# A change to a kernel

A Trainium2 kernel in Tile. Each change is traced through the code before it is run; then its result is given, and at the end why.

## The inputs

From the reference program:

~~~python
D_MODEL = 1024
BATCH = 1
SEQ = 512
DEPTH = 2
DEC_BATCH = 8
DEC_SEQ = 4
PAST_LEN = 4096
PAGE_SIZE = 128
N_META = 16
N_AB = (DEPTH + 1) // 2
N_C = DEPTH // 2
GLA_HEADS = 4
GLA_DK = D_MODEL // 4
GLA_DV = D_MODEL // 2
GLA_HK = GLA_DK // GLA_HEADS
GLA_HV = GLA_DV // GLA_HEADS
GLA_GATE_RANK = 16
GLA_GATE_NORM = 16.0
GLA_CHUNK = 16
GLA_COLS = 2 * GLA_DK + 2 * GLA_DV + GLA_GATE_RANK
RWKV_DIM = D_MODEL // 2
RWKV_HEAD = 64
RWKV_HEADS = RWKV_DIM // RWKV_HEAD
RWKV_DECAY_RANK = 64
RWKV_A_RANK = 64
RWKV_GATE_RANK = 128
RWKV_COLS = 3 * RWKV_DIM + RWKV_DECAY_RANK + RWKV_A_RANK + RWKV_GATE_RANK
RWKV_GN_EPS = 64e-5
AB_COLS = GLA_COLS + RWKV_COLS
AB_OUT = GLA_DV + RWKV_DIM
GDN_HEADS = 8
GDN_HEAD = 128
GDN_DIM = GDN_HEADS * GDN_HEAD
GDN_CONV = 4
GDN_CHUNK = 64
C_COLS = 4 * GDN_DIM + 2 * GDN_HEADS
D_FF = 2816
FFN_CONV = 3
LN_EPS = 1e-5
NORM_EPS = 1e-6
DEEPNORM_ALPHA = (2.0 * DEPTH) ** 0.25
DEEPNORM_BETA = (8.0 * DEPTH) ** -0.25
~~~

The reference program's inputs, by name, type and shape:

~~~text
x_prompt: float32 [1, 512, 1024]
x_sample: float32 [8, 4, 1024]
state_gla: float32 [1, 8, 4, 64, 128]
state_rwkv: float32 [1, 8, 8, 64, 64]
state_rwkv_shift: float32 [1, 8, 1024]
state_gdn: float32 [1, 8, 8, 128, 128]
state_gdn_conv: float32 [1, 8, 3, 3072]
state_ffn_conv: float32 [2, 8, 2, 2816]
meta_tokens: float32 [16, 1024]
w_in_ab: float32 [1, 1024, 3344]
gla_gate_w2: float32 [1, 16, 256]
gla_gate_b: float32 [1, 256]
gla_norm_g: float32 [1, 512]
rwkv_mu: float32 [1, 1792]
rwkv_w0: float32 [1, 512]
rwkv_w2: float32 [1, 64, 512]
rwkv_a0: float32 [1, 512]
rwkv_a2: float32 [1, 64, 512]
rwkv_g2: float32 [1, 128, 512]
rwkv_k_k: float32 [1, 512]
rwkv_k_a: float32 [1, 512]
rwkv_r_k: float32 [1, 8, 64]
rwkv_ln_g: float32 [1, 512]
rwkv_ln_b: float32 [1, 512]
w_out_ab: float32 [1, 1024, 1024]
w_in_c: float32 [1, 1024, 4112]
gdn_conv_w: float32 [1, 4, 3072]
gdn_A_log: float32 [1, 8]
gdn_dt_bias: float32 [1, 8]
gdn_norm_g: float32 [1, 128]
w_out_c: float32 [1, 1024, 1024]
w_up: float32 [2, 1024, 5632]
ffn_conv_w: float32 [2, 3, 2816]
ffn_conv_b: float32 [2, 2816]
w_down: float32 [2, 2816, 1024]
ln_mix_g: float32 [2, 1024]
ln_mix_b: float32 [2, 1024]
ln_ffn_g: float32 [2, 1024]
ln_ffn_b: float32 [2, 1024]
~~~

## The kernel

This version passes the check below. Parts that the changes do not touch are left out, as marked.

~~~python
import math
from itertools import chain
from contextlib import ExitStack, contextmanager
import numpy as np
import concourse.bass as bass
import concourse.tile as tile
from concourse import mybir
CFG = {'FE': 0, 'NA': 8, 'R0': 0.35, 'R1': 0.8, 'O0': 1000, 'O1': 600, 'RO': 0, 'R2': 0.3, 'R3': 0.3, 'O2': 1500, 'O3': 1500, 'NW': 2, 'CV': 1, 'LC': 0, 'GS': 0, 'XM': 1, 'ST': 0, 'WV': 0, 'SO': 0, 'RS': 0, 'FP': 0, 'P0': 2, 'P1': 2, 'PC': 1, 'PE': 1}
cfg = lambda n, d: CFG.get(n, d)
OFF = cfg('OFF', 1000)
F32 = mybir.dt.float32
F32R = mybir.dt.float32r
F16 = mybir.dt.float16
U32 = mybir.dt.uint32
AF = mybir.ActivationFunctionType
ALU = mybir.AluOpType
PSUM = bass.MemoryType.PSUM
D = 1024
KT = 8
NP = 528
NS = 32
NT = 560
NX = 568
NFF = 22
PARTS = ((0, 8), (8, 8), (16, 6))
TILES = [(0, 112), (112, 112), (224, 112), (336, 96), (432, 128)]
ALPHA = math.sqrt(2.0)
LN_EPS = 1e-5
NORM_EPS = 1e-6
GN_EPS = 64e-5
ES = math.exp(-0.5)
VEC = {}
# ... lines 33 to 41 left out
NVEC = _n
class K:
    def __init__(self, ctx, tc, a, o):
        self.ctx, self.tc, self.nc, self.a, self.o = ctx, tc, tc.nc, a, o
        self.cp = ctx.enter_context(tc.tile_pool(name="const", bufs=1))
        self.table = False
        self.rp = ctx.enter_context(tc.tile_pool(name="rp", bufs=1))
        self.wp = ctx.enter_context(tc.tile_pool(name="wp", bufs=2))
        self.nw, self.every = 0, 1
        self.cut = KT
        self.side, self.rate, self.credit, self.pre, self.raw, self.lo = None, 0, 0, [], [], None
    def consts(self):
# ... lines 54 to 56 left out
        self.ident16 = self.cp.tile([128, 128], F16, name="ident16")
# ... lines 58 to 60 left out
        self.sel = self.cp.tile([128, 128], F32R, name="sel")
        nc.scalar.mul(self.sel, self.ones, self.pick[:, 2:3])
        s, w = VEC["lmg0"][0], 64
        self.neg = self.cp.tile([128, w], F32, name="neg")
        nc.vector.tensor_scalar_mul(self.neg, self.vec[:, s : s + w], -1.0)
        self.o1r = self.cp.tile([128, 128], F32R, name="o1r")
        nc.scalar.copy(self.o1r, self.o1024)
        self.mid = self.cp.tile([128, NT], F32, name="mid")
        self.eps = {}
        for v in (LN_EPS, NORM_EPS, 4 * NORM_EPS, 512 * NORM_EPS**2, GN_EPS, 1.0):
            t = self.cp.tile([128, 1], F32, name=f"eps{len(self.eps)}")
# ... lines 72 to 74 left out
    def later(self):
        tc = self.tc
        p = tc.cur_priority
        tc.cur_priority = p + 1000000
        yield
        tc.cur_priority = p
    def const(self, name, shape):
        t = self.cp.tile(shape, F32, name=name)
        self.nc.sync.dma_start(t, self.a[name])
        return t
    def v(self, name, i=0, n=1):
        s, w = VEC[name]
        return self.vec[:, s + i : s + i + n]
    def centre(self, bank, xh):
        for c, m in H280:
            ps = bank("pc")
            for i in range(KT):
                self.nc.tensor.matmul(ps[:, :m], self.o1r, xh[:, i, c : c + m], start=(i == 0), stop=(i == KT - 1))
            self.nc.scalar.copy(self.mid[:, c : c + m], ps[:, :m])
    def split(self, src, hi, lo, eng=None):
        self.nc.scalar.copy(hi, src)
        (eng or self.nc.vector).tensor_sub(lo, src, hi.bitcast(F32))
    def x_tiles(self, pool=None):
        return tuple((pool or self.xp).tile([128, KT, NX], F32R, tag=t, name=t) for t in ("xh", "xl"))
    def r_tile(self):
        return self.rp.tile([128, KT, NT], F32, tag="r", name="r")
    def ahead(self, src, k):
        self.pre.append(self.prepared(src, k))
    def aheads(self, *srcs):
        for src in srcs:
            self.ahead(src, KT)
            yield
    def weights(self, src, k):
        return self.pre.pop(0) if self.pre else self.prepared(src, k)
    def fetch(self, src, k):
        raw = self.wp.tile([128, KT, 128], F32, tag="wraw", name="wraw", bufs=cfg("RB", 3))
        self.nc.sync.dma_start(raw[:, :k, : src.shape[-1]], src)
        return raw
    def proj_n(self, pool, src, xh, xl, cols, evict, room=None):
        w, _ = self.prepared(src, KT, room) if room else self.weights(src, KT)
        for c, m in cols:
            ps = pool.tile([128, 512], F32, tag="pj", name="ph")
            for i in range(KT):
                for x in (xh, xl):
                    self.nc.tensor.matmul(
                        ps[:64, :m], w[:, i], x[:, i, c : c + m], start=(i == 0 and x is xh), stop=(i == KT - 1 and x is xl)
                    )
            evict(slice(c, c + m), ps[:64, :m])
            yield
    def prepared(self, src, k, room=None):
        raw = self.raw.pop(0) if self.raw else self.fetch(src, k)
        w = room or [self.wp.tile([128, KT, 128], F32R, tag=t, name=t) for t in ("wh", "wl")]
        n = src.shape[-1]
        wh, wl = (w[0][:, :, :n], w[0][:, :, n : 2 * n]) if n < 128 else (x[:, :k] for x in w)
        self.nw += 1
        for i in range(0, k, self.cut):
            s = slice(i, min(k, i + self.cut))
            self.split(raw[:, s, :n], wh[:, s], wl[:, s], self.lo if self.nw % self.every == 0 else None)
        return (w[0][:, :, : 2 * n], None) if n < 128 else (wh, wl)
    def accum(self, ps, w, k, xh, xl, c, m, part=None):
        for i in part or range(k):
            for n, (a, x) in enumerate(((w[0], xh), (w[0], xl), (w[1], xh))):
                self.nc.tensor.matmul(
                    ps[:, :m], a[:, i, :], x[:, i, c : c + m], start=(i == 0 and n == 0), stop=(i == k - 1 and n == 2)
                )
    def proj(self, ps, src, k, xh, xl, cols):
        w = self.weights(src, k)
        for j, (c, m) in enumerate(cols):
            self.accum(ps[:, j], w, k, xh, xl, c, m)
    def proj_h(self, pool, src, k, xh, xl, cols, evict):
        w = self.weights(src, k)
        for c, m in cols:
            ps = pool.tile([128, 512], F32, tag="pj", name="ph")
            self.accum(ps, w, k, xh, xl, c, m)
            evict(slice(c, c + m), ps[:, :m])
            yield
    def beside(self, gen, rate, off=OFF):
        self.side, self.rate, self.credit, self.off = gen, rate, 0.0, off
    def tick(self):
        self.credit += self.rate
        tc = self.tc
        while self.side is not None and self.credit >= 1:
            self.credit -= 1
            tc.cur_priority = tc.cur_priority + self.off
            if next(self.side, self) is self:
                self.side = None
            tc.cur_priority = tc.cur_priority - self.off
    def rest(self, off=0):
        if self.side is not None:
            self.tc.cur_priority = self.tc.cur_priority + off
            for _ in self.side:
                pass
            self.tc.cur_priority = self.tc.cur_priority - off
        self.side = None
# ... lines 169 to 197 left out
    def log_exp(self, after):
        if self.table:
            return None
        self.table = True
        i = self.nc.scalar.preload_act_table_set("natural_log_exp_and_others")
        self.behind(i, after)
        return i
    def tanh(self, out, x, **a):
        self.table = False
        return self.nc.scalar.activation(out, x, AF.Tanh, **a)
    def behind(self, ins, first):
        if first is None:
            return
        self.tc.add_manual_dep(
            ins.ins, first.ins.name, mybir.DependencyInfo(mybir.DependencyClass.NoSync, mybir.DependencyReason.SCHED_ONLY),
            reason="table set",
        )
    def small_h(self, bank, lhsT, rhs, evict, log_exp=False):
        for c, m in H280:
            ps = bank("psm")
            last = self.nc.tensor.matmul(ps[:, :m], lhsT, rhs[:, c : c + m], start=True, stop=True)
            if log_exp and c == 0:
                table = self.log_exp(last)
            i = evict(slice(c, c + m), ps[:, :m])
            if log_exp:
                self.behind(i, table)
    def small(self, ps, lhsT, rhs, cols, start=True, stop=True):
        for j, (c, m) in enumerate(cols):
            self.nc.tensor.matmul(ps[:, j, :m], lhsT, rhs[:, c : c + m], start=start, stop=stop)
def room_for_reads(k, pool, **a):
    z = pool.tile([128, 576], F32, name="zq", **a)
    k.nc.gpsimd.memset(z, 0.0)
    return z
def sample_reads(k, z, xs, load, ps):
    for n, x in enumerate(xs):
        own = z[:, 32 * n : 32 * n + 544].rearrange("p (b w) -> p b w", w=68)[:, :, 0:4]
        k.nc.gpsimd.tensor_copy(own, x.rearrange("p (b c) -> p b c", c=4))
    for b in range(8):
        if b % 4 == 0:
            s = load(b // 4)
        k.nc.tensor.matmul(ps, z[:, 64 * b : 64 * b + 64], s[:, b % 4], start=(b == 0), stop=(b == 7))
def stack(k, x, a, quarters):
    nc = k.nc
    hi, q = slice(96, 128), [slice(32 * i, 32 * i + 32) for i in range(4)]
    h, l = (1, 2) if quarters == "hlhl" else (2, 1)
    nc.scalar.copy(a[q[3]], x[hi])
    nc.vector.tensor_sub(a[q[l]], x[hi], a.bitcast(F32)[q[3]])
    nc.gpsimd.tensor_copy(a[q[h]], a.bitcast(F32)[q[3]])
    nc.scalar.copy(a[q[0]], a.bitcast(F32)[q[l]])
class Tags:
    def __init__(self, pool, own):
        self.pool, self.own = pool, own
    def tile(self, shape, dt, tag, **a):
        return self.own.get(tag, self.pool).tile(shape, dt, tag=tag, **a)
class Banks:
    def __init__(self, tc, es, name, turn):
        self.pools = [es.enter_context(tc.tile_pool(name=f"{name}{i}", bufs=1, space=PSUM)) for i in range(4)]
        self.turn, self.kept = list(turn), False
    def tile(self, *a, **b):
        n = next(n for n in self.turn if n or not self.kept)
        self.turn.remove(n)
        self.turn.append(n)
        return self.pools[n].tile(*a, **b)
def weave(*gens):
    gens = list(gens)
    while gens:
        for g in list(gens):
            if next(g, g) is g:
                gens.remove(g)
        yield
def run(*gens):
    for g in gens:
        for _ in g:
            pass
H280 = [(0, 280), (280, 280)]
HX = [(0, 284), (284, 284)]
HC = [(0, 264), (264, 296)]
def h2(ap, n=280):
    return ap.rearrange("p (h c) -> p h c", c=n)
class Span:
    def __init__(self, t0):
        self.t0, self.pr, self.nt = t0, NP - t0, NT - t0
        self.w, self.c = self.nt // 2, self.pr // 2
        self.halves = [(0, self.w), (self.w, self.w)]
        self.conv = [(0, self.c), (self.c, self.c + NS)]
ALL = Span(0)
LAST = Span(12)
def ffn(k, l, sn, xh, xl, r, pp, lead, nxt):
    nc, tc = k.nc, k.tc
    P, N, C, G = sn.pr, sn.nt, sn.c, sn.pr + 2
    E = G + 46
    with ExitStack() as es:
        sp = es.enter_context(tc.tile_pool(name=f"ffn{l}", bufs=2))
        hp = es.enter_context(tc.tile_pool(name=f"ffnh{l}", bufs=1))
        cs = hp.tile([128, NFF, 8, 2], F32, name="cs")
        nc.scalar.dma_start(cs, k.a["s_ffn"][l])
        cn = hp.tile([128, NFF, 9, 2], F32, name="cn")
        hh = hp.tile([128, KT, N], F32R, name="hh")
        hl = hp.tile([128, KT, N], F32R, name="hl")
        ln = LN(k, es, f"f{l}", sp, pp, r, sn)
        for f0, nf in PARTS:
            for j in range(nf):
                f = f0 + j
                if f == PARTS[1][0] + 4:
                    pc = pp.tile([128, 2, 512], F32, tag="pj", name="pc")
# ... lines 303 to 309 left out
                else:
                    pg, pu = (pp.tile([128, 2, 512], F32, tag="pj", name=n) for n in ("pg", "pu"))
                    k.proj(pg, k.a["w_up"][l, 2 * f], KT, xh, xl, sn.conv)
                    k.proj(pu, k.a["w_up"][l, 2 * f + 1], KT, xh, xl, sn.conv)
                gp = sp.tile([128, 578], F32, tag="gp", name="gp")
# ... lines 315 to 322 left out
                ac = sp.tile([128, 578], F32, tag="ac", name="ac")
# ... lines 324 to 328 left out
                th = sp.tile([128, 578], F32, tag="th", name="th")
                k.tanh(th[:, 0:E], ac[:, 0:E], scale=0.5)
                nc.vector.scalar_tensor_tensor(th[:, 0:E], th[:, 0:E], 1.0, ac[:, 0:E], op0=ALU.add, op1=ALU.mult)
                h = sp.tile([128, N], F32, tag="h", name="h")
# ... lines 333 to 342 left out
            if f0 + nf < NFF:
                for m in range(KT):
                    pd = pp.tile([128, 2, 512], F32, tag="pj", name="pd")
# ... lines 346 to 355 left out
def out_proj(k, l, sn, name, y, residual, pp):
    nc, tc = k.nc, k.tc
    with ExitStack() as es:
        hp = es.enter_context(tc.tile_pool(name=f"oph{l}", bufs=1))
        mh = hp.tile([128, KT, sn.nt], F32R, name="mh")
        ml = hp.tile([128, KT, sn.nt], F32R, name="ml")
# ... lines 362 to 368 left out
def mixed(k, y, mh, ml, sn):
    for c, w in sn.halves:
        s = slice(c, c + w)
        for m in range(KT):
            k.split(y[:, m, sn.t0 + c : sn.t0 + c + w], mh[:, m, s], ml[:, m, s])
class LN:
    def __init__(self, k, es, name, sp, pp, r, sn, alpha=1.0):
        self.k, self.pp, self.r, self.sn, self.alpha = k, pp, r, sn, alpha
        pool = lambda n, bufs=1: es.enter_context(k.tc.tile_pool(name=f"ln{name}{n}", bufs=bufs))
        self.wps = {m: pool(m) for m in (2, 3, 4, 5, 6, 7, 0, 1)}
        hp, self.sp = pool(""), sp or pool("q", 2)
        h = lambda n: [hp.tile([128, 2, sn.w], F32, tag=f"{n}{i}", name=n) for i in range(2)]
        self.sq, self.lead = h("lnsq"), None
        self.sum, self.c = (hp.tile([128, 2, sn.w], F32, name=n) for n in ("lnsum", "lnc"))
        u = None if sp else hp.tile([128, 2, sn.w], F32, name="lnu")
        self.u = lambda m: u[:, m % 2] if u is not None else sp.tile([128, 578], F32, tag="gp", name="lnu")[:, 0 : sn.w]
    def bank(self, name):
        return self.pp.tile([128, 2, 512], F32, tag="pj", name=name)
    def run(self, src, n, xh, xl, g, b, nxt):
        k = self.k
        room = lambda t, m, n=n: self.wps[m].tile([128, n, 128], F32R, name=t)
# ... lines 390 to 439 left out
    def square(self, s, p):
        q = self.sp.tile([128, 578], F32, tag="th", name="lnq")[:, 0 : self.sn.nt].rearrange("p (h c) -> p h c", h=2)
        return q, self.k.nc.scalar.square(q, self.r[:, 2 * p : 2 * p + 2, s])
# ... lines 443 to 473 left out
def tiles(w):
    return w.reshape(-1, 128, w.shape[1] // 128, 128).transpose(2, 1, 0, 3)
def cols(v):
    return v.reshape(-1, 128).T
def consts():
# ... lines 479 to 484 left out
    I, O = np.eye(128), np.ones((128, 128))
# ... lines 486 to 512 left out
    def put(name, x):
        s, w = VEC[name]
        vec[:, s : s + w] = x
# ... lines 516 to 564 left out
        s_gla=i["state_gla"][0].transpose(1, 2, 0, 3).reshape(2, 128, 8, 128),
# ... lines 566 to 573 left out
def pairs(b, L):
    return max(0, -(-(L - b) // (2 * b)))
def upper(ap, b, L):
    m = pairs(b, L)
    if m == 1:
        return ap[..., 0:b]
    return ap[..., 0 : 2 * b * m].rearrange("... (k c) -> ... k c" if len(ap.shape) == 2 else "p n (k c) -> p n k c", c=2 * b)[..., 0:b]
def lower(ap, b, L):
    full = L // (2 * b)
    out = []
    if full:
        out.append(ap[:, :, 0 : full * 2 * b].rearrange("p n (k c) -> p n k c", c=2 * b)[:, :, :, b : 2 * b])
    if L - full * 2 * b > b:
        out.append(ap[:, :, full * 2 * b + b : L])
    return out
def tri_inverse(k, pool, pp, tag, lv, a, Wr, L, n):
    nc = k.nc
    two = lambda name: pool.tile([128, 2, n, 128], F16, tag="so" + tag, name=name, bufs=2)
    ps = lambda name: pp.tile([128, n, 128], F32, tag="mx" + tag, name=name)
# ... lines 593 to 595 left out
    Xs = [pool.tile([128, n, 128], F16, tag="X" + tag, name="X"), wx[:, 1]]
# ... lines 597 to 603 left out
    for q in range(1, 7):
# ... lines 605 to 609 left out
        X = Xs[q % 2]
# ... lines 611 to 643 left out
def tri_solve(k, pool, pp, tag, sub, W, ah, al, idr, R, L):
    nc = k.nc
    _, kd, n, w = R.shape
    m = min(n, 512 // (kd * w))
    tl = lambda name: pool.tile([128, kd, m, w], F32R, tag="so" + tag, name=name, bufs=2)
    def prod(name, terms):
        t = pp.tile([128, m, kd, w], F32, tag="mx" + tag, name=name)
        for i in range(m):
            e = min(m, i + max(1, 256 // (kd * w)))
            for j, (a, x) in enumerate(terms):
                y = x[:L, :, i:e].rearrange("p k n v -> p n k v")
                nc.tensor.matmul(t[:L, i:e], a(h0 + i), y, start=(j == 0), stop=(j == len(terms) - 1))
        return t[:L].rearrange("p n k v -> p k n v")
# ... lines 657 to 665 left out
        p1 = prod("p1", [(lambda i: idr[:L, :L], x0), (h(ah), x0), (h(al), x0)])
# ... lines 667 to 675 left out
class RWKV:
    def __init__(self, k, keep, core, pj, mx, y):
        self.k, self.kp, self.pc, self.pj, self.mx, self.y = k, keep, core, pj, mx, y
        self.prs, self.bk = {}, {}
        self.idr = keep.tile([128, 128], F32R, name="idr")
        k.nc.scalar.mul(self.idr, k.ident, -1.0)
    def load(self, pool, name, shape):
        t = pool.tile(shape, F32, name=name)
        self.k.nc.sync.dma_start(t, self.k.a[name])
        return t
    def consts(self):
        self.g2 = self.load(self.kp, "g2", [128, 512])
        self.msk = self.load(self.kp, "m_bk", [128, 2, 2, 128])
        self.lv = self.load(self.kp, "lv", [128, 7, 128])
    def lora(self, g0, sp, xh, xl):
# ... lines 691 to 693 left out
        h = lambda n, w: sp.tile([128, w], F32, name=n)
# ... lines 695 to 701 left out
        self.wa = sp.tile([128, NT], F32, name="wa")
        yield from self.zrow(12, self.wa)
        k.tanh(self.wa[0:64], self.wa[0:64])
        self.gl = self.kp.tile([128, NT], F32, name="gl")
# ... lines 706 to 709 left out
    def zrow(self, i, z):
        k, nc = self.k, self.k.nc
        zb = self.sp.tile([128, 1 + NX], F32, tag="zb", name="zb", bufs=cfg('ZB', 1))
        zm = self.sp.tile([128, NX], F32, tag="zm", name="zm", bufs=cfg('ZM', 1))
        nc.gpsimd.memset(zb[:, 0:1], 0.0)
        def evict(s, ps):
            nc.scalar.copy(zb[:, 1 + s.start : 1 + s.stop], ps)
            nc.scalar.activation(zm[:, s], ps, AF.Copy, scale=self.omu[:, i : i + 1])
# ... lines 718 to 720 left out
        st(z, zb[:, 0:NT], mu, zm[:, 0:NT], op0=ALU.mult, op1=ALU.add)
        first = lambda t: t[:, NP:NT].rearrange("p (b c) -> p b c", c=4)[:, :, 0:1]
        st(first(z), zb[:, 1 + NT : 1 + NX].unsqueeze(2), mu, first(zm), op0=ALU.mult, op1=ALU.add)
    def pair(self, p):
        k, nc, y = self.k, self.k.nc, self.y
        st, act = nc.vector.scalar_tensor_tensor, nc.scalar.activation
        small = lambda w, x, f, *t: k.small_h(lambda n: self.stb(n, (128, 512)), w, x, f, *t)
        P = lambda name, w=NT: self.kp.tile([128, w], F32, tag=f"{name}{p}", name=name)
        T = lambda name: self.sp.tile([128, NT], F32, tag=name, name=name)
        cs = slice(128 * p, 128 * p + 128)
        pool = self.g0 if p < 2 else self.kp
        ra = pool.tile([128, 2, NT], F32, tag=f"ra{p}", name="ra")
        r0, a0 = ra[:, 0], ra[:, 1]
        if p % 2 == 0:
            bn2 = pool.tile([128, 2, NT], F32, tag=f"bn{p}", name="bn")
            self.bk[p // 2] = (bn2, y[:, 6:8] if p < 2 else self.kp.tile([128, 2, NT], F32, tag="kt", name="kt"))
        bn, kt = (x[:, p % 2] for x in self.bk[p // 2])
        v = y[:, 4 + p] if p < 2 else P("vf")
        bo = y[:, p]
        kr, c = T("kr"), T("cum")
# ... lines 741 to 753 left out
        pe = self.pc.tile([128, 13], F32, tag=f"pe{p}", name="pe", bufs=1)
        for i, (t0, L) in enumerate(TILES[:4]):
            nc.gpsimd.tensor_copy(pe[:, i : i + 1], r0[:, t0 + L - 1 : t0 + L])
        nc.gpsimd.tensor_copy(pe[:, 4:5], r0[:, NP - 1 : NP])
        nc.gpsimd.tensor_copy(pe[:, 5:13].unsqueeze(2), r0[:, NP:NT].rearrange("p (b c) -> p b c", c=4)[:, :, 3:4])
# ... lines 759 to 769 left out
        yield
        self.prs[p] = dict(p=p, ra=ra, bn=bn, kt=kt, vf=v, pe=pe)
    def spare(self, i, shape, name, dt=F32):
        return self.pc.tile(shape, dt, tag=("sp0", "sp1")[i], name=name, bufs=1)
    def stb(self, name, shape=(128, 2, 128)):
        return self.mx.tile(list(shape), F32, tag="st", name=name, bufs=cfg('SB', 2))
    def prep(self, prs, i):
        k, nc = self.k, self.k.nc
        mm = nc.tensor.matmul
        t0, L = TILES[i]
        ty = int(i == 4)
        tl = slice(t0, t0 + L)
        c0 = 0 if i else 1
        par = str(i % 2)
        P = lambda tag, shape, dt=F32: self.pc.tile(shape, dt, tag=tag + par, name=tag, bufs=1)
        bank = lambda shape, name: self.mx.tile(shape, F32, tag=f"mx{par}", name=name)
        tk = P("tk", [128, 2, 3, 128])
        R = P("R", [128, 2, 4, 64])
        for j, d in enumerate(prs):
            pt = bank([128, 4, 128], "pt")
            for n, x in enumerate((d["bn"], d["kt"], d["vf"], d["ra"][:, 1])):
                if n < 3 or i:
                    nc.tensor.transpose(pt[:L, n], x[:, tl], k.ident)
            nc.scalar.copy(tk[:L, j], pt[:L, 0:3])
            if i:
# ... lines 795 to 797 left out
        for j, d in enumerate(prs):
            pms = [bank([128, 2, 2, 128], "pm") for h in range(2)]
            for n, x in enumerate((d["bn"], d["kt"])):
                for h in range(2):
                    hs = slice(64 * h, 64 * h + 64)
                    mm(pms[h][:L, n, :, :L], x[hs, tl], d["ra"][hs, :, tl], start=True, stop=True)
            for n, x in ((1, ma), (0, mr)):
                for h in range(2):
# ... lines 806 to 815 left out
        W = tri_inverse(k, self.pc, self.mx, par, self.lv, ma[:, 0], P("Wr", [128, 4, 128], F32R), L, 4)
# ... lines 817 to 830 left out
        G = None
        if i:
            pg = bank([128, 2, 128], "pg")
            G = P("al", [128, 2, 128])
# ... lines 835 to 838 left out
    def read_states(self, prs):
        k, nc = self.k, self.k.nc
        ps, zq = self.stb("psr"), room_for_reads(k, self.pc, tag="ma1", bufs=1)
        for j, d in enumerate(prs):
            def load(n):
                sb = self.pc.tile([128, 4, 128], F32, tag=("sp0", "sp1", "ah1", "Wr1")[2 * j + n], name="sb", bufs=1)
                nc.sync.dma_start(sb, k.a["s_rwkv"][d["p"]][:, 4 * n : 4 * n + 4])
                return sb
            sample_reads(k, zq, [d["ra"][:, n, NP:NT] for n in range(2)], load, ps[64:128, j])
        sr = self.kp.tile([128, 2, 128], F32, name="sr")
        nc.scalar.copy(sr[64:128], ps[64:128])
        return sr
    def step(self, prs, i, q, S):
        k, nc = self.k, self.k.nc
        mm = nc.tensor.matmul
        t0, L = TILES[i]
        ty = int(i == 4)
        LP = 96 if ty else L
        tk, m, u0, G = q["tk"], q["mr"], q["u0"], q["G"]
        U = u0
        if i:
            U = self.pc.tile([128, 4, 64], F32, tag="U", name="U", bufs=1)
# ... lines 861 to 867 left out
        py = self.stb("py")
        for j, d in enumerate(prs):
            if i:
                mm(py[:, j, :LP], S[:, j], d["ra"][:, 0, t0 : t0 + LP], start=True, stop=False)
            if ty:
                mm(py[:, j, LP:L], q["sr"][64:96, j], k.ident[64:96, 64:96], start=False, stop=False)
            for h in range(2):
                hs = slice(64 * h, 64 * h + 64)
                mm(py[hs, j, :L], tk[:L, j, 2, hs], m[:L, 1, 2 * j + h, :L], start=(i == 0), stop=False)
                mm(py[hs, j, :L], U[:L, 2 * j + h], m[:L, 0, 2 * j + h, :L], start=False, stop=True)
        nc.scalar.copy(self.bk[prs[0]["p"] // 2][1][:, :, t0 : t0 + L], py[:, :, :L])
        k.tick()
        pS = self.stb("pS")
# ... lines 881 to 884 left out
        SP = self.pc.tile([128, 2, 128], F32, tag="SP", name="SP", bufs=1)
# ... lines 886 to 896 left out
    def sample_states(self, prs, tk, U, S):
        k, nc = self.k, self.k.nc
        P = lambda tag, shape, dt=F32: self.pc.tile(shape, dt, tag=tag + "1", name=tag, bufs=1)
        so2 = P("ma", [128, 2, 8, 64])
        for j, d in enumerate(prs):
            for h in range(2):
                hs = slice(64 * h, 64 * h + 64)
                nc.sync.dma_start(so2[hs, j], k.a["s_rwkv"][d["p"]][hs, :, hs])
        ks, us = [P(t, [128, 2, 3, 64], F32R) for t in ("ah", "al")], P("Wr", [128, 2, 4, 64], F32R)
        stack(k, U, us[:, 0], "hhll")
# ... lines 907 to 910 left out
        for j, d in enumerate(prs):
# ... lines 912 to 927 left out
            nc.vector.tensor_mul(so, so, d["pe"][:, 5:13].unsqueeze(2).to_broadcast([128, 8, 64]))
            nc.sync.dma_start(k.o["rwkv_s"][p], so)
            for h in range(2):
                hs = slice(64 * h, 64 * h + 64)
                nc.sync.dma_start(k.o["rwkv_p"][p][hs], S[hs, j, hs])
    def finish(self, g, c0, c1):
        k, nc = self.k, self.k.nc
# ... lines 935 to 962 left out
    def core(self, g):
        nc = self.k.nc
        prs = [self.prs[2 * g], self.prs[2 * g + 1]]
        S = self.pc.tile([128, 2, 128], F32, tag="S", name="S", bufs=1)
# ... lines 967 to 985 left out
class GLA:
    NAMES = ["q0", "q1", "k0", "k1", "v0", "v1", "v2", "v3", "g0", "g1", "g2", "g3"]
    def __init__(self, k, dram):
        self.k = k
        self.z = {n: dram.tile([128, NT], F32, name=f"z_{n}") for n in self.NAMES}
    def project(self, pj, stage, xh, xl, names):
        k, nc = self.k, self.k.nc
        for i, n in enumerate(names):
            s = stage.tile([128, NT], F32, tag=("zb", "zm")[i % 2], name="st", bufs=cfg(('ZB', 'ZM')[i % 2], 1))
            def evict(c, ps):
                if n[0] == "g":
                    k.tanh(s[:, c], ps, scale=0.5)
                    nc.vector.scalar_tensor_tensor(s[:, c], s[:, c], 1.0, ps, op0=ALU.add, op1=ALU.mult)
                else:
                    nc.scalar.copy(s[:, c], ps)
            yield from k.proj_h(pj, k.a["w_ab"][14 + self.NAMES.index(n)], KT, xh, xl, H280, evict)
            nc.gpsimd.dma_start(self.z[n], s)
    def decay(self, pj, stage, keep, xh, xl):
        k, nc = self.k, self.k.nc
        self.keep = keep
        gw2 = stage.tile([128, 512], F32, tag="w2a2", name="gw2")[0:64, 0:256]
        nc.scalar.dma_start(gw2, k.a["gw2"])
        lo = stage.tile([128, NT], F32, tag="kr", name="lo")
        yield from k.proj_n(pj, k.a["w_lo"][0], xh, xl, H280, lambda c, ps: nc.scalar.copy(lo[:64, c], ps))
        self.b, self.e1, self.e2 = b, e1, e2 = [keep.tile([128, 2, NT], F32, tag=t, name=t) for t in ("ra0", "bn0", "ra1")]
        for p in range(2):
            bias = k.v("gate_b", p)
            for c, m in H280:
                pg = pj.tile([128, 512], F32, tag="pj", name="pgate")
# ... lines 1015 to 1035 left out
        self.eb = eb = keep.tile([128, 2, 13], F32, name="eb")
        for i, (t0, L) in enumerate(TILES):
            end = NP if i == 4 else t0 + L
            nc.gpsimd.tensor_copy(eb[:, :, i : i + 1], b[:, :, end - 1 : end])
        seqs = lambda t: t[:, :, NP:].rearrange("p j (b c) -> p j b c", c=4)
# ... lines 1041 to 1049 left out
    def core(self, es, mx, side, oT):
# ... lines 1051 to 1053 left out
        p1 = es.enter_context(tc.tile_pool(name="gl1", bufs=1, side=side))
        p2 = es.enter_context(tc.tile_pool(name="gl2", bufs=2, side=side))
        bank = lambda shape, name: mx.tile(shape, F32, tag="gl", name=name)
        mlm = p1.tile([128, 2, 128], F32, name="mlm")
        nc.scalar.dma_start(mlm, k.a["m_lm"])
        kbs = [[p1.tile([128, 4, 128], F32, tag=f"kb{p}{s}", name="kb") for s in range(2)] for p in range(2)]
        ats = [p1.tile([128, 4, 128], F32, name=f"at{s}") for s in range(2)]
# ... lines 1061 to 1063 left out
        prs = []
        os, qm = p1.tile([128, 4, 32], F32, name="os"), p1.tile([128, 2, 32], F32, name="qm")
        for p in range(2):
            q, kk, qt = (p1.tile([128, NT], F32, name=f"{n}{p}") for n in ("q", "k", "qt"))
            nc.sync.dma_start(q, self.z[f"q{p}"])
            nc.sync.dma_start(kk, self.z[f"k{p}"])
            b, e1, e2 = self.b[:, p], self.e1[:, p], self.e2[:, p]
            st(qt, q, 0.125, e1, op0=ALU.mult, op1=ALU.mult)
            nc.vector.tensor_mul(e2, kk, e2)
            nc.scalar.activation(e1, b, AF.Exp)
            st(q, q, 0.125, e1, op0=ALU.mult, op1=ALU.mult)
            S = p1.tile([128, 128], F32, name=f"S{p}")
            nc.gpsimd.memset(S, 0.0)
            sb = p1.tile([128, 8, 128], F32, name=f"sb{p}")
            nc.scalar.dma_start(sb, k.a["s_gla"][p])
            prs.append(dict(qt=qt, qs=q, k=kk, kh=e2, b=b, eb=self.eb[:, p], S=S, sb=sb))
        yield
        def read(p):
            d = prs[p]
            nc.gpsimd.memset(qm, 0.0)
            for h in range(2):
                hs = slice(64 * h, 64 * h + 64)
                nc.gpsimd.tensor_copy(qm[hs, h], d["qs"][hs, NP:])
            pr = bank([128, 8, 2, 4], "pr")
            for n in range(8):
                mm(pr[:, n], d["sb"][:, n], qm[:, :, 4 * n : 4 * n + 4], start=True, stop=True)
            nc.scalar.copy(os[:, 2 * p : 2 * p + 2].rearrange("p h (b c) -> p b h c", c=4), pr)
            nc.gpsimd.tensor_tensor(d["sb"], d["sb"], d["eb"][:, 5:13].unsqueeze(2).to_broadcast([128, 8, 128]), op=ALU.mult)
        for i, (t0, L) in enumerate(TILES):
            ty = int(i == 4)
            LP = 96 if ty else L
            tl = slice(t0, t0 + L)
            vf = p2.tile([128, 4, 128], F32, tag="vf", name="vf")
            for h in range(4):
                nc.sync.dma_start(vf[:, h, :L], self.z[f"v{h}"][:, tl])
            pv = bank([128, 4, 128], "pv")
            for h in range(4):
                nc.tensor.transpose(pv[:L, h], vf[:, h, :L], k.ident)
            vt = p2.tile([128, 4, 128], F32, tag="vt", name="vt")
            nc.scalar.copy(vt[:L], pv[:L])
            pk = bank([128, 2, 128], "pk")
            for p, d in enumerate(prs):
                nc.tensor.transpose(pk[:L, p], d["kh"][:, tl], k.ident)
            kh = p2.tile([128, 2, 128], F32, tag="kh", name="kh", bufs=1)
            nc.scalar.copy(kh[:L], pk[:L])
            yield
            kb = [kbs[p][ty] for p in range(2)]
            bl = blocks(L)
            for p, d in enumerate(prs):
                for n, (a, w) in enumerate(bl):
                    samp = ty and n == 3
                    s = slice(96 if samp else 0, a + w)
                    src = slice(t0 + s.start, t0 + s.stop)
                    if samp:
                        nc.scalar.activation(kb[p][:, n, s], d["b"][:, src], AF.Exp, scale=-1.0)
                    else:
                        ref = d["b"][:, t0 + a + 15 : t0 + a + 16]
                        nc.scalar.activation(kb[p][:, n, s], d["b"][:, src], AF.Exp, scale=-1.0, bias=ref)
                    nc.vector.tensor_mul(kb[p][:, n, s], kb[p][:, n, s], d["k"][:, src])
            yield
            pa = [bank([128, 2, 128], f"pa{h}") for h in range(2)]
            for p, d in enumerate(prs):
                for n, (a, w) in enumerate(bl):
                    for h in range(2):
                        hs = slice(64 * h, 64 * h + 64)
                        mm(pa[h][a : a + w, p, :L], d["qt"][hs, t0 + a : t0 + a + w], kb[p][hs, n, :L], start=True, stop=True)
            at = ats[ty]
            for h in range(2):
# ... lines 1132 to 1139 left out
            aT = p2.tile([128, 4, 128], F32, tag="aT", name="aT")
# ... lines 1141 to 1143 left out
            for p, d in enumerate(prs):
                for h in range(2):
                    hs = slice(64 * h, 64 * h + 64)
                    mm(po[h][:, p, :L], vt[:L, 2 * p + h], aT[:L, 2 * h + p, :L], start=True, stop=(i == 0))
                    if i:
                        mm(po[h][:, p, :LP], d["S"][hs], d["qs"][hs, t0 : t0 + LP], start=False, stop=True)
            for h in range(2):
                nc.scalar.copy(oT[:, h::2, tl], po[h][:, :, :L])
            if ty:
                nc.vector.tensor_add(oT[:, :, NP:], oT[:, :, NP:], os)
            yield
            for p, d in enumerate(prs):
# ... lines 1156 to 1159 left out
                if ty:
                    nc.sync.dma_start(k.o["gla_p"][p], d["S"])
            if i < 2:
                read(i)
            if i == 2:
                yield from self.finish(p1, prs, bank, oT, 0)
        if cfg("GL", 1):
            yield from self.finish(p1, prs, bank, oT, 280)
        yield from self.sample_states(p1, p2, prs, bank, kh, vt)
        if not cfg("GL", 1):
            yield from self.finish(p1, prs, bank, oT, 280)
    def sample_states(self, p1, p2, prs, bank, kh, vt):
        k, nc = self.k, self.k.nc
        ks = p1.tile([128, 512], F32R, tag="kb00", name="ks")[:, 0:384].rearrange("p (j g c) -> p j g c", j=2, g=3)
        nc.gpsimd.memset(ks.bitcast(F32)[:, :, 1], 0.0)
        vs = p2.tile([128, 4, 128], F32R, tag="aT", name="vs")
        stack(k, kh.rearrange("p j (h c) -> p j h c", h=2), ks[:, :, 0::2], "hlhl")
        stack(k, vt, vs, "hhll")
        for p, d in enumerate(prs):
            for n in range(2):
                bs = slice(4 * n, 4 * n + 4)
                ps = bank([128, 4, 128], "ps")
                for h in range(2):
                    vm = p2.tile([128, 4, 128], F32R, tag="vf", name="vm")
# ... lines 1184 to 1187 left out
                    nc.tensor.matmul(ps, ks[:, p, h : h + 2].rearrange("p g c -> p (g c)"), vm, start=(h == 0), stop=(h == 1))
                nc.vector.tensor_add(d["sb"][:, bs], d["sb"][:, bs], ps)
            yield
            nc.sync.dma_start(k.o["gla_s"][p], d["sb"])
    def finish(self, p1, prs, bank, o, c):
        k, nc = self.k, self.k.nc
        st = nc.vector.scalar_tensor_tensor
        s = slice(c, c + 280)
        qs = [d[t][:, s] for d in prs for t in ("k", "b")]
        zs = [d[t][:, s] for d in prs for t in ("qt", "qs")]
        for h in range(4):
            nc.sync.dma_start(zs[h], self.z[f"g{h}"][:, s])
            nc.scalar.square(qs[h], o[:, h, s])
        yield
        def scale(h, t, pb):
            st(o[:, h, s], o[:, h, s], k.v("gla_g", h), pb, op0=ALU.mult, op1=ALU.mult)
        room = prs[0]["kh"][:, s], self.keep.tile([128, NT], F32R, tag="bn0", name="rh"), prs[1]["kh"][:, s]
# ... lines 1205 to 1209 left out
CW = 584
class GDN:
    def __init__(self, k, es, pj, mx, xh, xl, dram, ov):
        self.k, self.pj, self.mx, self.xh, self.xl, self.dram = k, pj, mx, xh, xl, dram
        nc, tc = k.nc, k.tc
        self.pk = es.enter_context(tc.tile_pool(name="gdk", bufs=1))
        self.p1 = es.enter_context(tc.tile_pool(name="gd1", bufs=1))
        self.p2 = es.enter_context(tc.tile_pool(name="gd2", bufs=3))
        self.zg = [dram.tile([128, NT], F32, name=f"zg{h}") for h in range(4)]
# ... lines 1219 to 1224 left out
        self.cn = self.p1.tile([128, 24, 9, 3], F32, name="cn")
        self.idr = self.p1.tile([128, 128], F32R, name="idr")
        nc.scalar.copy(self.idr, k.ident)
        self.eo = self.p1.tile([128, 32], F32, name="eo")
        nc.vector.memset(self.eo, 128.0 * NORM_EPS)
    def load(self, name, shape):
        t = self.p1.tile(shape, F32, name=name)
        self.k.nc.scalar.dma_start(t, self.k.a[name])
        return t
    def tb(self, shape, name):
        return self.mx.tile(shape, F32, tag="st", name=name)
    def t1(self, tag, name):
        return self.p2.tile([128, 587], F32, tag=tag, name=name)
    def tokens(self):
        k, nc = self.k, self.k.nc
        cum = self.p1.tile([128, 2, 2, 128], F32, tag="E0", name="cum")
        room = self.p1.tile([128, 4, 128], F32, tag="kt0", name="room").rearrange("p a b -> p (a b)")
        used = [0]
        def T(*shape):
            n = math.prod(shape)
            used[0] += n
            return room[:, used[0] - n : used[0]].rearrange("p (a b) -> p a b", b=shape[-1])
# ... lines 1247 to 1249 left out
        wlo = self.p1.tile([128, 4, 128], F32R, tag="Wr0", name="wlo").rearrange("p a b -> p (a b)").rearrange("p (a b) -> p a b", b=64)
# ... lines 1251 to 1254 left out
        alike = ((slice(0, 3), 112), (slice(3, 4), 96), (slice(4, 5), 128))
        for i, (t0, L) in enumerate(TILES):
            nc.tensor.matmul(pt[:L, i], ba[:64, t0 : t0 + L], k.pick[:64, 3:19], start=True, stop=True)
        for i, L in alike:
            nc.vector.tensor_copy(tk[:L, i], pt[:L, i])
# ... lines 1260 to 1281 left out
        self.eg = self.p1.tile([128, 5, 8], F32, name="eg")
        for i, (t0, L) in enumerate(TILES):
            ty = int(i == 4)
            LP = 96 if ty else L
# ... lines 1286 to 1288 left out
        for i, L in alike:
# ... lines 1290 to 1295 left out
        self.egs = self.p1.tile([128, 8, 8], F32, name="egs")
        nc.scalar.activation(self.egs, pe, AF.Exp)
        K = lambda n: self.p1.tile([128, 5, 8], F32, name=n)
# ... lines 1299 to 1305 left out
        row = self.p1.tile([128, 8, 128], F32, tag="R0", name="row")[0:8, 0:5]
        nc.gpsimd.memset(row, 0.0)
        for i, (t0, L) in enumerate(TILES):
            pr = self.tb([8, 128], "pr")
            nc.tensor.transpose(pr[:, :L], gt[:L, i], k.ident[:L, :L])
            nc.scalar.copy(row[:, i, :L], pr[:, :L])
        self.rows = self.dram.tile([8, 5, 128], F32, name="rows")
        nc.sync.dma_start(self.rows, row)
    def conv(self, c, out, z=None):
        k, nc = self.k, self.k.nc
# ... lines 1316 to 1319 left out
        def evict(s, ps):
            nc.scalar.copy(cp[:, 3 + s.start : 267 + s.start], ps[:, 0:264])
            if s.start:
                nc.scalar.copy(sq[:, :, 3:7], ps[:, 264:296].rearrange("p (b c) -> p b c", c=4))
# ... lines 1324 to 1347 left out
    def gates(self, g):
        k, nc = self.k, self.k.nc
        if g:
            self.z = self.pk.tile([128, 4, 2, NT], F32, tag="kq0", name="zs")[:, :, 0]
        for h in range(4 * g, 4 * g + 4):
            z = self.z[:, h - 4] if g else self.t1("cp", "sg")
            def evict(s, ps):
                k.tanh(z[:, s], ps, scale=0.5)
                nc.vector.scalar_tensor_tensor(z[:, s], z[:, s], 1.0, ps, op0=ALU.add, op1=ALU.mult)
            yield from k.proj_h(self.pj, k.a["w_c"][24 + h], KT, self.xh, self.xl, H280, evict)
            if g == 0:
                nc.gpsimd.dma_start(self.zg[h], z[:, 0:NT])
    def inputs(self, g):
        k, nc = self.k, self.k.nc
        self.kq[g] = kq = self.pk.tile([128, 4, 2, NT], F32, tag=f"kq{g}", name="kq")
        def key(j):
            yield from self.conv(8 + 4 * g + j, kq[:, j, 0], None if g else self.ov[1][:, j])
            nc.scalar.square(self.ov[g][:, j], kq[:, j, 0])
# ... lines 1366 to 1369 left out
        def scale(j, s, pb):
            nc.vector.tensor_mul(kq[:, j, 0, s], kq[:, j, 0, s], pb)
# ... lines 1372 to 1383 left out
    def norm(self, pieces, terms, eps, use, tag):
        room = self.t1("ac", "rs"), self.p2.tile([128, 587], F32R, tag="ac", name="rh"), self.t1("cp", "rl")
        pool = self.pj if tag == "pj" else self.mx
        return self.k.norm(lambda n: pool.tile([128, 512], F32, tag=tag, name=n), room, pieces, terms, eps, use)
    def prep(self, g, kq, i):
        k, nc = self.k, self.k.nc
        mm = nc.tensor.matmul
        t0, L = TILES[i]
        ty = int(i == 4)
        tl = slice(t0, t0 + L)
        c0 = 0 if i else 1
        par = str(i % 2)
        P = lambda tag, shape, dt=F32: self.p1.tile(shape, dt, tag=tag + par, name=tag)
        bank = lambda shape, name: self.mx.tile(shape, F32, tag=f"mx{par}", name=name)
# ... lines 1398 to 1401 left out
        for j in range(4):
            nc.tensor.transpose(pk[:L, j], kq[:, j, 0, tl], k.ident)
        nc.vector.tensor_mul(kt[:L], pk[:L], bc(self.w))
        if i:
            nc.vector.tensor_mul(R[:L, 0], pk[:L], bc(self.egm))
        pv = bank([128, 4, 128], "pv")
        for j in range(4):
            nc.tensor.transpose(pv[:L, j], self.ov[g][:, j, tl], k.ident)
        nc.scalar.mul(R[:L, 1], pv[:L], 0.5)
        k.tick()
        Gr = P("Gr", [128, 4, 128])
        nc.sync.dma_start(Gr, self.rows[hs, i].unsqueeze(0).to_broadcast([128, 4, 128]))
        E, A = P("E", [128, 4, 128]), P("A", [128, 4, 128])
        for j in range(4):
# ... lines 1416 to 1424 left out
        for m in range(2):
            pm = bank([128, 2, 2, 128], "pm")
            for j in range(2):
                mm(pm[:L, j, :, :L], kq[:, 2 * m + j, 0, tl], kq[:, 2 * m + j, :, tl], start=True, stop=True)
            for n, x in enumerate((A, E)):
                x = x[:L, 2 * m : 2 * m + 2, :L]
# ... lines 1431 to 1435 left out
        if i:
            nc.scalar.activation(Gr[:, :, :L], Gr[:, :, :L], AF.Exp)
            if ty:
                ks = self.p1.tile([128, 4, 32], F32, tag="ks", name="ks")
                nc.vector.scalar_tensor_tensor(ks, kq[:, :, 0, NP:NT], -1.0, Gr[:, :, 96:128], op0=ALU.mult, op1=ALU.mult)
            nc.gpsimd.tensor_mul(Gr[:, :, :L], Gr[:, :, :L], kq[:, :, 1, tl])
        k.tick()
        sr = None
        if ty and cfg("GS", 1):
            sr = self.read_states(g, ks, Gr, R, bank)
        W = tri_inverse(k, self.p1, self.mx, par, self.lv, A, P("Wr", [128, 4, 128], F32R), L, 4)
# ... lines 1447 to 1450 left out
        G = None
        if i:
            pg = bank([128, 4, 128], "pg")
            G = P("al", [128, 4, 128])
            for j in range(4):
                nc.tensor.transpose(pg[:, j, :L], R[:L, 0, j], k.ident[:L, :L])
            nc.scalar.copy(G[:, :, :L], pg[:, :, :L])
        return dict(kt=kt, mr=E, u0=R[:, 1], G=G, qt=Gr, sr=sr)
    def spare(self, i, name, turn=0, dt=F32):
        tag = (("sp0", "sp1"), ("E1", "A1"), ("Gr1", "kt1"))[turn % 3][i]
        return self.p1.tile([128, 4, 128], dt, tag=tag, name=name)
    def read_states(self, g, ks, qt, R, bank):
        k, nc = self.k, self.k.nc
        ps, zq = bank([128, 4, 128], "psr"), room_for_reads(k, self.p1, tag="A1")
        for j in range(4):
            def load(n):
                tag = "sp%d" % ((2 * j + n) % cfg("SPN", 2))
                sb = self.p1.tile([128, 4, 128], F32, tag=tag, name="sb")
                nc.sync.dma_start(sb, k.a["s_gdn"][4 * g + j][:, 4 * n : 4 * n + 4])
                return sb
            sample_reads(k, zq, (qt[:, j, 96:128], ks[:, j]), load, ps[64:128, j])
        sr = self.p1.tile([128, 4, 128], F32, name="sr")
# ... lines 1473 to 1475 left out
    def step(self, g, kq, i, q, S):
        k, nc = self.k, self.k.nc
        mm = nc.tensor.matmul
        t0, L = TILES[i]
        ty = int(i == 4)
        LP = 96 if ty else L
        tl = slice(t0, t0 + L)
        kt, m, u0, G, qt = q["kt"], q["mr"], q["u0"], q["G"], q["qt"]
        U = u0
        if i:
            U = self.p1.tile([128, 4, 128], F32, tag="U", name="U")
# ... lines 1487 to 1497 left out
        py = self.tb([128, 4, 128], "py")
# ... lines 1499 to 1513 left out
        if ty:
            ks, us = (self.p1.tile([128, 4, 128], F32R, tag=t, name=n) for t, n in (("ah0", "kst"), ("al0", "ust")))
# ... lines 1516 to 1549 left out
        def scale(j, s, pb):
            st(o[:, j, s], o[:, j, s], k.v("gdn_g"), pb, op0=ALU.mult, op1=ALU.mult)
# ... lines 1552 to 1562 left out
    def core(self, g, early=0):
        nc, kq = self.k.nc, self.kq[g]
        S = self.p1.tile([128, 4, 128], F32, tag="S", name="S")
# ... lines 1566 to 1576 left out
RATES = cfg("R0", .35), cfg("R1", .6), cfg("R2", .25), cfg("R3", .25)
OFFS = cfg("O0", OFF), cfg("O1", OFF), cfg("O2", OFF), cfg("O3", OFF)
NA = cfg("NA", 8)
DRAM = bass.MemoryType.DRAM
def ab_layer(k):
    nc, tc = k.nc, k.tc
    y = k.r_tile()
    dram = k.ctx.enter_context(tc.tile_pool(name="dram0", bufs=1, space=DRAM))
    gla = GLA(k, dram)
    with ExitStack() as es:
        mx = Tags(None, {t: es.enter_context(tc.tile_pool(name=f"{t}a", bufs=2, space=PSUM)) for t in ("mx0", "mx1", "st")})
        keep = es.enter_context(tc.tile_pool(name="rwk", bufs=1))
        core = es.enter_context(tc.tile_pool(name="rwc", bufs=1))
        late = es.enter_context(tc.tile_pool(name="rwl", bufs=1))
        late = {t: late for t in ("ma1", "ah1", "al1", "Wr1", "sp0", "sp1", "tk0", "U", "S", "pe0", "pe1", "pe2", "pe3")}
        core = Tags(core, late)
        g0 = es.enter_context(tc.tile_pool(name="rwg0", bufs=1, side="right"))
        with ExitStack() as e1:
            pj = e1.enter_context(tc.tile_pool(name="pj0", bufs=4 - cfg('SB', 2), space=PSUM))
            xp = e1.enter_context(tc.tile_pool(name="xin", bufs=1, side="right"))
            xh, xl = k.x_tiles(xp)
            with tc.tile_pool(name="x0", bufs=6, side="right") as p:
                sh = keep.tile([128, KT, 9], F32, name="sh")
                for m in range(KT):
                    t = p.tile([128, NX], F32, tag="x0", name="x0")
# ... lines 1602 to 1612 left out
            k.scan = keep.tile([128, NT], F32, name="scan")
            nc.sync.dma_start(k.scan, k.a["scan"])
            stage = e1.enter_context(tc.tile_pool(name="stage0", bufs=1, side="right"))
            rw = RWKV(k, keep, core, pj, mx, y)
            run(rw.lora(g0, stage, xh, xl), rw.pair(0), rw.pair(1))
            k.centre(lambda n: pj.tile([128, 512], F32, tag="pj", name=n), xh)
# ... lines 1619 to 1625 left out
        with ExitStack() as e2:
            gp = e2.enter_context(tc.tile_pool(name="glp", bufs=4 - cfg('SB', 2), space=PSUM))
# ... lines 1628 to 1632 left out
    k.xp = k.ctx.enter_context(tc.tile_pool(name="xp", bufs=1, side="right"))
    def from_input(r, m, sn):
        nc.sync.dma_start(r, k.a["x"][:, m, 0:NT])
        nc.gpsimd.tensor_sub(r, r, k.mid)
# ... lines 1637 to 1645 left out
def c_layer(k, xh, xl, y):
    nc, tc = k.nc, k.tc
    dram = k.ctx.enter_context(tc.tile_pool(name="dram1", bufs=1, space=DRAM))
    with ExitStack() as es:
        pj = es.enter_context(tc.tile_pool(name="pj1", bufs=2, space=PSUM))
        mx = Tags(None, {t: es.enter_context(tc.tile_pool(name=f"{t}c", bufs=2, space=PSUM)) for t in ("st", "mx0", "mx1")})
        gd = GDN(k, es, pj, mx, xh, xl, dram, y)
        k.centre(lambda n: pj.tile([128, 512], F32, tag="pj", name=n), xh)
# ... lines 1654 to 1675 left out
    def residual(r, m, sn):
        nc.gpsimd.tensor_add(r, xh.bitcast(F32)[:, m, sn.t0 : NT], xl.bitcast(F32)[:, m, sn.t0 : NT])
        nc.vector.tensor_sub(r, r, k.mid[:, sn.t0 :])
# ... lines 1679 to 1682 left out
def trunk(tc, a, o):
    with ExitStack() as ctx:
        k = K(ctx, tc, a, o)
        x = ab_layer(k)
        c_layer(k, *x)
OUTS = dict(
# ... lines 1689 to 1707 left out
def kernel(**inputs):
    import concourse.bacc as bacc
    from concourse.bass_utils import run_bass_kernel_spmd
    nc = bacc.Bacc("TRN2", target_bir_lowering=False, num_devices=1)
    arrays = pack(inputs)
    a = {n: nc.dram_tensor("in_" + n, x.shape, F32, kind="ExternalInput").ap() for n, x in arrays.items()}
    o = {n: nc.dram_tensor("out_" + n, s, F32, kind="ExternalOutput").ap() for n, s in OUTS.items()}
    with tile.TileContext(nc) as tc:
        trunk(tc, a, o)
    r = run_bass_kernel_spmd(nc, [{"in_" + n: x for n, x in arrays.items()}], core_ids=[0])
    return unpack({n: r.results[0]["out_" + n] for n in OUTS})
~~~

## The check

Each version is built for the chip and then run in the instruction-level simulator with its race detector on. The run must end, and the outputs must be finite and agree with the reference within bounds. A version can fail by a data race, a semaphore race, a deadlock, NaN or inf, wrong values, a read of memory that it has not written, or a refusal by the build. The simulator fills memory that was never written with NaN and refuses most reads of bytes that still belong to an earlier tile. Tile gives a tile its slot at its first write; tiles of one tag take their slots in the order in which the code first writes them, while other ready work may be reordered; a deadlock over slots is found when the kernel is built.

## Change 1, to the kernel above

~~~diff
--- before.py
+++ after.py
@@ -1063,10 +1063,19 @@
         blocks = lambda L: [(32 * i, min(32, L - 32 * i)) for i in range((L + 31) // 32)]
         prs = []
         os, qm = p1.tile([128, 4, 32], F32, name="os"), p1.tile([128, 2, 32], F32, name="qm")
+        def values(i):
+            t0, L = TILES[i]
+            vf = p2.tile([128, 4, 128], F32, tag="vf", name="vf")
+            for h in range(4):
+                nc.sync.dma_start(vf[:, h, :L], self.z[f"v{h}"][:, t0 : t0 + L])
+            return vf
+        first = values(0)
+        qkt = [[p1.tile([128, NT], F32, name=f"{n}{p}") for n in ("q", "k", "qt")] for p in range(2)]
+        for n in (1, 0):
+            for p in range(2):
+                nc.sync.dma_start(qkt[p][n], self.z[f"{'qk'[n]}{p}"])
         for p in range(2):
-            q, kk, qt = (p1.tile([128, NT], F32, name=f"{n}{p}") for n in ("q", "k", "qt"))
-            nc.sync.dma_start(q, self.z[f"q{p}"])
-            nc.sync.dma_start(kk, self.z[f"k{p}"])
+            q, kk, qt = qkt[p]
             b, e1, e2 = self.b[:, p], self.e1[:, p], self.e2[:, p]
             st(qt, q, 0.125, e1, op0=ALU.mult, op1=ALU.mult)
             nc.vector.tensor_mul(e2, kk, e2)
@@ -1075,9 +1084,9 @@
             S = p1.tile([128, 128], F32, name=f"S{p}")
             nc.gpsimd.memset(S, 0.0)
             sb = p1.tile([128, 8, 128], F32, name=f"sb{p}")
-            nc.scalar.dma_start(sb, k.a["s_gla"][p])
             prs.append(dict(qt=qt, qs=q, k=kk, kh=e2, b=b, eb=self.eb[:, p], S=S, sb=sb))
-        yield
+        for _ in range(4):
+            yield
         def read(p):
             d = prs[p]
             nc.gpsimd.memset(qm, 0.0)
@@ -1093,9 +1102,7 @@
             ty = int(i == 4)
             LP = 96 if ty else L
             tl = slice(t0, t0 + L)
-            vf = p2.tile([128, 4, 128], F32, tag="vf", name="vf")
-            for h in range(4):
-                nc.sync.dma_start(vf[:, h, :L], self.z[f"v{h}"][:, tl])
+            vf = values(i) if i else first
             pv = bank([128, 4, 128], "pv")
             for h in range(4):
                 nc.tensor.transpose(pv[:L, h], vf[:, h, :L], k.ident)
@@ -1107,6 +1114,8 @@
             kh = p2.tile([128, 2, 128], F32, tag="kh", name="kh", bufs=1)
             nc.scalar.copy(kh[:L], pk[:L])
             yield
+            if i < 2:
+                nc.scalar.dma_start(prs[i]["sb"], k.a["s_gla"][i])
             kb = [kbs[p][ty] for p in range(2)]
             bl = blocks(L)
             for p, d in enumerate(prs):
~~~

### Trace

**Step 1. The hunks, in order.**
- Hunk 1a: adds `values(i)`, which allocates `vf` (pool `p2` = "gl2", tag "vf", bufs=2, [128,4,128] F32) and issues four sync DMAs from `self.z["v0".."v3"][:, t0:t0+L]`. `first = values(0)` is called before the pair loop.
- Hunk 1b: the six tiles q0, k0, qt0, q1, k1, qt1 (pool `p1`, [128,560] F32) are allocated in `qkt`. Their four DMAs are issued in the order k0, k1, q0, q1.
- Hunk 2: removes the scalar-queue DMA into `sb{p}` from the pair loop. One `yield` becomes four.
- Hunk 3: trip 0 uses `first`; trips 1 to 4 call `values(i)`.
- Hunk 4: after the first `yield` of trips 0 and 1, a scalar-queue DMA fills `prs[i]["sb"]` from `s_gla[i]`.

No PSUM tile and no hand-written semaphore is touched.

**Step 2. Indices in `qkt`.**
`qkt[p]` is `[q, k, qt]`. For n=1, `'qk'[1]` is "k", so `qkt[p][1]` receives `z["k0"]`, `z["k1"]`. For n=0, `qkt[p][0]` receives `z["q0"]`, `z["q1"]`. `q, kk, qt = qkt[p]` unpacks in the same order. The names, and so the default tags, are still `q0, k0, qt0, q1, k1, qt1`, one tile per tag with bufs=1. `qt` is first written by `st(qt, q, 0.125, e1, ...)` as before. Source and destination are both [128,560] F32, so no cast is asked of the sync queue. The Trainium skill, "DMA: Bandwidth & Descriptors", puts plain copies on SP or ACT.

**Step 3. Does the new load order matter to a reader?**
The same page states that HWDGE completion is not in issue order, so no reader may rest on queue order. The readers in the pair loop are `st(qt, q, ...)`, `nc.vector.tensor_mul(e2, kk, e2)` and the in-place `st(q, q, ...)`. Each is traced after the DMA that writes its tile, and Tile draws a read-after-write wait per tile. All four DMAs now stand ahead of all these readers, so every edge points the right way.

**Step 4. Are the DRAM tiles `z["v*"]` written before the hoisted read?**
`project` writes them with `nc.gpsimd.dma_start(self.z[n], s)`. The old read of v0..v3 came after one `yield` of `GLA.core`; the new one comes before it. If a generator woven with `core` still had `project` calls for v to trace, the hoist would read unwritten DRAM.

`project` needs `pj`, `stage`, `xh` and `xl`. In `ab_layer`, `pj`, `xp` and `stage` are all entered on `e1`. The pool "glp" is opened in the following `with ExitStack() as e2:`, after `e1` has closed. The call to `gla.core` and the calls to `project` are in left-out lines. The printed scopes put every projection inside `e1` and point to `core` running inside `e2`. On that reading all twelve `z` writes are traced before the first line of `core`.

**Step 5. Slots of tag "vf", two of them.**
- `first` is written at setup and takes slot A. Its four writes cover `vf[:, h, :112]`.
- Trip 0 reads `vf[:, h, :112]` in four transposes, after which A is free.
- Trip 1 (t0=112, L=112) takes B.
- Trip 2 (t0=224, L=112) takes A once trip 0's transposes are done.
- Trip 3 (t0=336, L=96) takes B and writes and reads `[:, h, :96]`.
- Trip 4 (t0=432, L=128) takes A with columns 432:560, which ends exactly at NT.
- `sample_states` then takes `vm` under the same tag.

The order of first writes is unchanged, and `values` uses the same slice as `tl`.

Can holding A longer close a cycle? Only GLA's own pool `p2` uses the tag. No other "vf" tile is written between `first` and trip 0's transposes. Those transposes need the DMA and a "gl" bank, and neither depends on a second "vf" slot.

The hoisted DMA may have to wait for the earlier owner of those bytes to release them. Any such owner, a tile of a pool closed before "gl2" opened, has its accesses traced earlier, so that wait points backwards.

**Step 6. Who writes `sb` before its first read?**
The readers are `read(p)`, with `mm(pr[:, n], d["sb"][:, n], ...)` and the in-place gpsimd multiply, and `sample_states`. `read(i)` is called at the end of the trip under `if i < 2:`.
- Trip 0: the DMA fills `prs[0]["sb"]` from `s_gla[0]` after the first yield, and `read(0)` comes at the end of the trip.
- Trip 1: the DMA fills `prs[1]["sb"]` from `s_gla[1]`, then `read(1)` follows.
- Trips 2 to 4: no load and no `read`.

Each `sb` is loaded once, whole ([128,8,128]), ahead of its first use. The multiply by `eb[:, 5:13]` is not overwritten afterwards, because no later load names the same tile. `sample_states` adds onto the scaled state as before.

Lines 1132 to 1143 and 1156 to 1159 are left out. The printed parts around them handle `at`, `aT`, `po` and `S`, and they also stand after the new DMA within trip 0. A use of `prs[1]["sb"]` there in trip 0 is not suggested by any printed line.

**Step 7. Late first write of `sb`, and its neighbours on the scalar queue.**
`sb0` and `sb1` now get their slots in trips 0 and 1. Each has a tag of its own in `p1`, so no other tile competes for the slot, and the pool's size is unchanged.

On ScalarE the DMA sits between `nc.scalar.copy(kh[:L], pk[:L])` and the `Exp` activations into `kb`. It shares no bytes with either, and it is not an activation, so the table bookkeeping in `k.table` is untouched by it. The removed DMA carried only the write of `sb`; the wait on it moves with the write and still guards `read(p)`.

**Step 8. Four yields instead of one.**
Three more ticks of the host generator pass before trip 0 is traced, so GLA's work shifts later against the RWKV work beside it. What do the two share?
- `oT` appears to lie in `y`, where RWKV keeps `y[:, 4 + p]` and `y[:, 6:8]` for p < 2. A later GLA write lands further behind RWKV's group-0 reads, which is the safe direction.
- The tags "ra0", "bn0" and "ra1" were taken in `decay`, which is unchanged.
- The banks use tag "gl" in their own pool.

If the host ends first, `rest()` drains the generator with `for _ in self.side`. The lines that start and drain it are left out.

The shift can interleave GLA's `Exp` activations with the activations of the RWKV work differently. The Trainium skill, "ScalarE: Activation LUTs", says a back-end pass places a table load before every activation that needs one, so the cost is time and not values.

**Step 9. Weighing.**
No fault was followed to a failure. Space, tags, shapes and PSUM groups are the same as before. The riskiest moved access is the read of `sb` in `read(i)`, and it is closed by `nc.scalar.dma_start(prs[i]["sb"], k.a["s_gla"][i])` earlier in the same trip. Next is the hoisted read of `z["v*"]`, closed by the end of the `e1` scope that holds `project`'s pools. A slot deadlock from the changed interleaving remains a small risk, since it rests on left-out lines. The forecast is that the version passes.

Verdict before the run: it passes the check (chance of passing: 88 in 100).

### Result

The version passed the check. It also gave the right result on a Trainium2 chip.

## Why change 1 passed

A near version read memory that it had not written, or went out of bounds:

~~~text
RuntimeError: Attempt to read data for sbuf tensor sb0_3615 (id: 323) accessed memory that's potentially conflicting with
  - xl_107 (line 98, 
~~~

From that version to this one:

~~~diff
--- before.py
+++ after.py
@@ -1070,7 +1070,4 @@
                 nc.sync.dma_start(vf[:, h, :L], self.z[f"v{h}"][:, t0 : t0 + L])
             return vf
-        def states():
-            for p, d in enumerate(prs):
-                nc.scalar.dma_start(d["sb"], k.a["s_gla"][p])
         first = values(0)
         qkt = [[p1.tile([128, NT], F32, name=f"{n}{p}") for n in ("q", "k", "qt")] for p in range(2)]
@@ -1107,6 +1104,4 @@
             tl = slice(t0, t0 + L)
             vf = values(i) if i else first
-            if i == 1:
-                states()
             pv = bank([128, 4, 128], "pv")
             for h in range(4):
@@ -1120,4 +1115,6 @@
             nc.scalar.copy(kh[:L], pk[:L])
             yield
+            if i < 2:
+                nc.scalar.dma_start(prs[i]["sb"], k.a["s_gla"][i])
             kb = [kbs[p][ty] for p in range(2)]
             bl = blocks(L)
~~~

The change moves the load of the sample state `sb` out of the pair loop, so the order of the write and the first read of `sb0` and `sb1` was the place most exposed. The rule comes from the code and the message: for most reads, the bytes of a tile that are read must be written under its own name before that read. `read(i)` runs under `if i < 2:` at the end of trips 0 and 1 and reads `d["sb"][:, n]` in a matmul. The passing version puts `nc.scalar.dma_start(prs[i]["sb"], k.a["s_gla"][i])` earlier in the same trip under the same condition, so each tile is filled whole before `read(i)`.

The near version loaded both tiles through `states()` under `if i == 1:`. That is early enough for `read(1)`, but `read(0)` at the end of trip 0 comes before it. The message names `sb0_3615` as the tensor read and `xl_107` as the tile whose memory it conflicts with. `xl` comes from `k.x_tiles(xp)`, a pool of the closed `e1` scope, so those bytes still belonged to it. The message does not name the reading instruction; it is likely the first `mm(pr[:, n], d["sb"][:, n], ...)` of `read(0)`. In the kernel before the change, the DMA in the pair loop protected this read. The near version on a chip: not run.

The trace in hindsight. Step 6 decided it: it ran trips 0 and 1 and found each `sb` load ahead of `read(i)`, the order that the near version broke for `sb0`. Two details were off, and neither touched the verdict. Step 8 counted three more ticks for the three extra yields, but `tick()` advances the side generator only when `credit` reaches 1 and all four printed `RATES` are below 1, so at any of those rates three yields take more than three ticks on average. Step 6 gave lines 1132 to 1143 as left out, but line 1140, which allocates `aT`, is printed. Steps 4 and 8 rested on left-out lines: where `project` and `gla.core` are called, and where `oT` lies, which step 8 gave as a guess. Step 6 could not see the left-out lines inside the trip. The result does not show where `oT` lies, but it settles the risks behind these doubts for this build: the hoisted read of `z["v0".."v3"]` met written data, no hidden line read `sb1` in trip 0, and the four yields gave no slot deadlock.

To carry over. When a load is moved from setup into a loop trip, find the first trip in which each destination tile is read and check that the trip condition on the load puts it earlier in the code than that read, tile by tile.
